# A change to a kernel

A Trainium2 kernel in Tile. Each change is traced through the code before it is run; then its result is given, and at the end why.

## The inputs

From the reference program:

~~~python
D_MODEL = 1024
BATCH = 1
SEQ = 512
DEPTH = 2
GRID_W = 64
CTX_LEN = 256
NA_HEAD_DIM = 64
NA_HEADS = (D_MODEL // 2) // NA_HEAD_DIM
NA_WIDTH = NA_HEADS * NA_HEAD_DIM
NA_KH = 8
NA_KW = 16
ML_HEAD_DIM = 128
ML_HEADS = (D_MODEL // 2) // ML_HEAD_DIM
ML_WIDTH = ML_HEADS * ML_HEAD_DIM
ML_CHUNK = 128
ML_GATE_CAP = 15.0
AB_IN_WIDTH = 3 * NA_WIDTH + 4 * ML_WIDTH + 4 * ML_HEADS
RW_HEAD_DIM = 64
RW_HEADS = D_MODEL // RW_HEAD_DIM
RW_DECAY_LORA = 64
RW_AAA_LORA = 64
RW_GATE_LORA = 160
RW_GN_EPS = 64e-5
D_FF = 4 * D_MODEL
ROPE_BASE = 10000.0
NORM_EPS = 1e-6
DEPTH_2 = 1
GLA_HEADS = 4
GLA_DK = 64
GLA_DV = 128
GLA_KEY = GLA_HEADS * GLA_DK
GLA_VAL = GLA_HEADS * GLA_DV
GLA_RANK = 16
GLA_CHUNK = 64
GATE_NORMALIZER = 16.0
POOL_WINDOWS = (2, 4, 8, 16)
POOL_GROUPS = 4
POOL_CH = 128
POOL_WIDTH = POOL_GROUPS * POOL_CH
N_BRANCHES = 2
N_EXPERTS = 16
D_EXPERT = 1024
EC_CAPACITY = 2
EPS = 1e-6
CTX_COLS = (GLA_KEY, GLA_VAL, GLA_RANK, GLA_RANK)
def setup_inputs(seed=0):
    out = dict(first_inputs(seed))
    for name, value in second_inputs(seed + 1).items():
        if name != "x":
            out[name + "_2"] = value
    return out
def setup_inputs(seed=0):
    import zlib
    import numpy as np
    out = dict(_drawn_inputs(seed))
    spreads = {}
    factors = {'na_q_norm': 8.0,
     'na_k_norm': 8.0,
     'na_rpb': 8.0,
     'ml_head_norm': 8.0,
     'rw_w1': 8.0,
     'rw_w2': 8.0,
     'rw_a0': 7.735,
     'rw_lnx_w': 6.684,
     'rw_lnx_b': 8.0,
     'ctx_2': 5.042,
     'c_ctx_2': 6.586,
     'ada_b_2': 3.948,
     'norm1_g_2': 8.0,
     'norm2_g_2': 8.0,
     'b_decay_2': 8.0,
     'gla_norm_g_2': 8.0,
     'pool_scale_2': 3.976,
     'final_norm_g_2': 2.858}
    for name, (base, spread) in spreads.items():
        noise = np.random.default_rng([zlib.crc32(name.encode()), seed]).standard_normal(out[name].shape)
        drawn = base * np.exp(spread * noise) if base else spread * noise
        out[name] = jnp.asarray(drawn.astype(out[name].dtype))
    for name, factor in factors.items():
        out[name] = (out[name] * factor).astype(out[name].dtype)
    return out
~~~

## The kernel

This version passes the check below. Parts that the changes do not touch are left out, as marked.

~~~python
import math
from contextlib import ExitStack
from functools import partial
import numpy as np
import concourse.bass as bass
import concourse.tile as tile
from concourse import mybir
F32 = mybir.dt.float32
F32R = mybir.dt.float32r
F16 = mybir.dt.float16
BF = mybir.dt.bfloat16
AF = mybir.ActivationFunctionType
ALU = mybir.AluOpType
AX = mybir.AxisListType
PSUM = bass.MemoryType.PSUM
T = 512
TC = 256
TT = T + TC
D = 1024
KD = D // 128
# ... lines 21 to 41 left out
        self.parts, self.at, self.n = [], {}, 0
# ... lines 43 to 46 left out
        self.at[name] = (self.n, self.n + a.shape[1])
# ... lines 48 to 82 left out
def constants_rw():
# ... lines 84 to 86 left out
    up, low = t[None, :] > q[:, None], t[None, :] < q[:, None]
# ... lines 88 to 177 left out
def layout(v):
# ... lines 179 to 194 left out
    for i, n in enumerate("rkv"):
        o["rw_" + n] = chunk_w(v["rw_w_rkv"][0][i])
    for n in ("w1", "a1"):
# ... lines 198 to 203 left out
    o["rw_g2"] = np.stack([g2[:128], np.concatenate([g2[128:]] * 3 + [np.zeros((32, D), g2.dtype)])])
    o["rw_o"] = chunk_w(v["rw_w_o"][0])
    o["ada2"] = np.ascontiguousarray(v["ada_w_2"][0].T).reshape(48, 128, D)
    c = np.stack([v["c"][0], v["c_ctx"], v["c_2"][0], v["c_ctx_2"]]).reshape(2, 2, 1, D).transpose(0, 2, 1, 3)
    o["cond"] = np.ascontiguousarray(np.broadcast_to(c, (2, 128, 2, D)))
# ... lines 209 to 221 left out
    for n in ("gate", "up", "down"):
        o["e_" + n] = chunk_e(v[f"w_{n}_e_2"][0])
    o["slots"] = np.ascontiguousarray(np.broadcast_to(np.arange(T, dtype=np.float32), (128, T)))
    for i in range(2):
        o[f"mlp1_{i}"] = chunk_w(v["mlp_w1"][i])
# ... lines 227 to 232 stand in the diff
AB_ORDER = """
d00 d01 d02 p00 d10 p01 p02 d11 p03 a0a a0b a0c a0d a0e a0f d12 a0g a0h a0i d20 a0j p10 d21 a0k a0l p11 d22
p12 g p13 a1a a1b a1c a1d d30 a1e a1f a1g p20 a1h a1i d31 a1j p21 a1k p22 a1l p23 a2a a2b a2c a2d a2e a2f a2g
a2h a2i a2j d32 a2k m00 p30 m01 p31 p32 a2l m02 p33 a3a a3b a3c a3d m03 a3e a3f a3g a3h a3i a3j a3k a3l m10 h0
# ... lines 237 to 240 left out
class Kern:
    def __init__(self, ctx, tc, ins, at, taps=None):
        self.tc, self.nc, self.i, self.taps = tc, tc.nc, ins, taps or {}
        self.cat, self.pat, self.cabt, self.crwt, self.crwh, self.cb2t = at
        self.n = 0
        self.tb = 6
        e = ctx.enter_context
        self.const = e(tc.tile_pool(name="const", bufs=1, reuse_waits="tile"))
# ... lines 249 to 251 left out
        self.small = e(tc.tile_pool(name="small", bufs=2, reuse_waits="tile"))
        nc = self.nc
        nca, npa = ins["consts"].shape[1], ins["params"].shape[1]
        self.P = self.const.tile([128, npa], F32, name="params")
        nc.sync.dma_start(self.P, ins["params"])
        self.C = self.const.tile([128, nca], F32, name="consts")
        nc.scalar.dma_start(self.C, ins["consts"])
# ... lines 259 to 265 left out
        self.ada = {}
    def open_w(self):
# ... lines 268 to 271 left out
        self.ps = e(tc.tile_pool(name=self.uid("ps"), bufs=4, space=PSUM, reuse_waits="tile"))
        self.acc = e(tc.tile_pool(name=self.uid("acc"), bufs=2, space=PSUM, reuse_waits="tile"))
    def open_x(self, width):
        tc = self.tc
        self.xw = width
        self.xst, self.wts = ExitStack(), ExitStack()
        if width:
            self.xp = self.xst.enter_context(tc.tile_pool(name=self.uid("xp"), bufs=KD, side="right", reuse_waits="tile"))
        self.wraw = self.wts.enter_context(tc.tile_pool(name=self.uid("wraw"), bufs=3, side="right", reuse_waits="tile"))
        self.wspl = self.wts.enter_context(tc.tile_pool(name=self.uid("wspl"), bufs=2, side="right", reuse_waits="tile"))
    def close_x(self):
        self.wts.close()
        self.xst.close()
    def close_w(self):
        self.close_x()
        self.wst.close()
    def xtile(self, name):
        return self.xp.tile([128, self.xw], F32, tag="x", name=self.uid(name))
    def load_x(self, eng):
        self.x = [self.xtile("x") for k in range(KD)]
        for k in range(KD):
            eng.dma_start(self.x[k], self.i["xT"][k])
# ... lines 294 to 299 left out
    def uid(self, s):
        self.n += 1
        return f"{s}_{self.n}"
# ... lines 303 to 305 left out
            self.nc.sync.dma_start(o if idx is None else o[idx], ap)
    def bank(self, name="b"):
        return self.ps.tile([128, 512], F32, tag="ps", name=self.uid(name))
# ... lines 309 to 316 stand in the diff
        sl = self.const.tile([128, 4, 8], F32, name="silu_c")
        nc.scalar.activation(sl, src, AF.Silu)
        self.cc = self.const.tile([128, 8, 32], F32, name="cc")
# ... lines 320 to 322 left out
    def ada_param(self, j, pool, wtile):
        nc = self.nc
        out = self.ada[0, j] = self.const.tile([128, 8, 2], F32, name=f"ada0_{j}")
        b = self.p("ada_b0")[:, 8 * j:8 * j + 8]
        r = {}
        def products(h, i):
            if i == 0:
                r[h] = pool.tile([128, 512], F32, tag="adar", name=self.uid("adar"), bufs=2)
            pr = self.wide("adar")[:, :512]
# ... lines 332 to 342 left out
        def columns(h):
# ... lines 344 to 348 left out
            nc.vector.scalar_tensor_tensor(o, o, 1.0 if j in (1, 4) else 0.0,
                                           b[:, 4 * h:4 * h + 4, None].to_broadcast([128, 4, 2]),
                                           op0=ALU.add, op1=ALU.add)
        return [[partial(products, h, 0), partial(products, h, 1), partial(columns, h)] for h in range(2)]
    def ada_side(self, layer, pool):
        nc = self.nc
        cb = pool.tile([128, 2, D], F32, name="condb", bufs=1)
# ... lines 356 to 380 stand in the diff
        nc.sync.dma_start(w, src)
        h = self.wspl.tile([128, n], F32R, tag="wh", name=self.uid("wh"))
        l = self.wspl.tile([128, n], F32R, tag="wl", name=self.uid("wl"))
        self.split(w, h, l, nc.gpsimd)
        return h, l
    def dense(self, ps, w, act, parts, k0=0, first=True, last=True):
        nc = self.nc
        h, l = w
        nk = h.shape[1] // 128
# ... lines 390 to 397 stand in the diff
        n = srcs[0].shape[1]
        ws = ws or [self.load_w(src, n) for src in srcs]
        ps = [self.wide(name) for _ in srcs]
        for k in range(n // 128):
            for p, w in zip(ps, ws):
                self.dense(p, [t[:, 128 * k:128 * k + 128] for t in w], act, parts, k0=k, first=(k == 0), last=(k == n // 128 - 1))
        return ps
    def rstd_cols(self, ss, n, scale, nrows=128):
        nc = self.nc
        v = self.small.tile([128, 8], F32, tag="rs_v", name=self.uid("rsv"))[:nrows, :n]
        y = self.small.tile([128, 8], F32, tag="rs_y", name=self.uid("rsy"))[:nrows, :n]
        nc.vector.tensor_scalar(v, ss, scale, 1e-6, op0=ALU.mult, op1=ALU.add)
        self.rsqrt(y, v, self.small.tile([128, 12], F32, tag="rs_t", name=self.uid("rst"))[:nrows, :n], cols=True)
        return y
    def rsqrt(self, y, v, t, cols=False):
# ... lines 413 to 416 left out
        else:
            nc.scalar.activation(t, v, AF.Ln)
            nc.scalar.activation(y, t, AF.Exp, scale=-0.5)
# ... lines 420 to 423 left out
    def squares_add(self, acc, x, k, parts, tmp, eng=None):
        lo, hi = parts[0][0], parts[-1][1]
        if k == 0:
            self.nc.scalar.activation(acc[:, lo:hi], x[:, lo:hi], AF.Square)
            self.nc.scalar.activation(self.warm, acc[:, :1], AF.Sqrt)
            return
        sq = tmp("sq")
        self.nc.scalar.activation(sq[:, lo:hi], x[:, lo:hi], AF.Square)
        eng = self.nc.vector if eng is None or k == KD - 1 else eng
        eng.tensor_tensor(acc[:, lo:hi], acc[:, lo:hi], sq[:, lo:hi], op=ALU.add)
    def rstd_tokens(self, acc, parts):
        nc = self.nc
        pc, t = self.bank("ssc"), 0
        for a, b in parts:
            for c in range(a, b, 128):
                nc.tensor.matmul(pc[:, 2 * t:2 * t + 2], acc[:, c:c + 128], self.ones[:, :2], start=True, stop=True)
                t += 1
        return self.rstd_cols(pc[:, 0:2 * t:2], t, 1.0 / D)
    def rstd_banks(self, y, parts):
        out, t = [], 0
        for a, b in parts:
            r = self.bank("rstd")[:, :b - a]
            for c in range(0, b - a, 128):
                self.nc.tensor.transpose(r[:, c:c + 128], y[:, t:t + 1].to_broadcast([128, 128]), self.ident)
                t += 1
            out.append(r)
        return out
    def modulate(self, tiles, sh, sc1, parts, pool):
        nc = self.nc
        r = self.rstd_banks(self.y, parts)
        out = []
        for k in range(KD):
            t = pool.tile([128, TT], F32, tag="tmp", name=self.uid("modt"), bufs=self.tb)
            h = pool.tile([128, TT], F32R, tag="ah", name=self.uid("ah"), bufs=KD)
            l = pool.tile([128, TT], F32R, tag="al", name=self.uid("al"), bufs=KD)
            for q, (a, b) in enumerate(parts):
                nc.vector.scalar_tensor_tensor(t[:, a:b], tiles[k][:, a:b], sc1[:, k, q:q + 1], r[q],
                                               op0=ALU.mult, op1=ALU.mult)
                nc.scalar.activation(h[:, a:b], t[:, a:b], AF.Identity, bias=sh[:, k, q:q + 1])
                nc.vector.scalar_tensor_tensor(l[:, a:b], t[:, a:b], sh[:, k, q:q + 1], h[:, a:b].bitcast(F32),
# ... lines 464 to 473 stand in the diff
        sh, sc, gt = (self.ada[layer, j] for j in (3, 4, 5))
        with tc.tile_pool(name=f"mlp{layer}", bufs=2, reuse_waits="tile") as pool:
            side = self.ada_side(layer + 1, pool)
# ... lines 477 to 502 stand in the diff
                    nc.sync.dma_start(self.x[k][:, T:], self.i["ctx2T"][k])
            for g in range(4):
                hid = up(g)
                if g == 3:
                    acc = tmp("acc")
                for f in range(KD):
# ... lines 509 to 521 stand in the diff
            def sqt(name):
                return pool.tile([128, TT], F32, tag="sq", name=self.uid(name), bufs=2)
            acc = pool.tile([128, TT], F32, name="acc", bufs=1)
            for k in range(KD):
                self.squares_add(acc, self.x[k], k, PARTS, sqt)
            self.y = self.rstd_tokens(acc, PARTS)
# ... lines 528 to 534 left out
                if late:
                    late()
                b()
                late = c
# ... lines 539 to 545 stand in the diff
            self.CB = {n: cab[:, a:b] for n, (a, b) in self.cabt.items()}
            qs8 = cp.tile([128, 1], F32, name="qn8")
            nc.vector.tensor_scalar(qs8, self.p("qn"), 0.125, None, op0=ALU.mult)
            act = self.modulate(self.x, self.ada[0, 0], self.ada[0, 1], PARTS, pool)
            def wside():
                return self.wraw.tile([128, 1024], F32, tag="wraw", name=self.uid("wada"))
            side = []
            for j in (2, 4, 3, 5):
                (a, b, c), (d, e, f) = self.ada_param(j, pool, wside)
                side += [a, b, partial(in_turn, d, c), e, f]
            cat = [self.xtile("cat") for f in range(8)]
            wi = self.i["ab_in"]
            first = dict(zip((0, 4), self.dense_pair("pqkv", [wi[0], wi[4]], act, PARTS)))
            def proj(f, name):
                if f in first:
                    return first.pop(f)
                ps = self.wide(name)
                self.dense(ps, self.load_w(wi[f], 1024), act, PARTS)
                if side and f != 8:
                    side.pop(0)()
# ... lines 566 to 568 left out
            def tmp(name):
                return pool.tile([128, TT], F32, tag="tmp", name=self.uid(name), bufs=6)
# ... lines 571 to 575 left out
            def gates():
                t = [num("gt").rearrange("p c t -> p (c t)")[:, :TT] for _ in range(4)]
                two = kw("gt").rearrange("p d c t -> p d (c t)")
                self.ml_gates(proj(28, "pg"), cp, t + [two[:, 0, :], two[:, 1, :]])
            def na_proj(f):
                st = {}
                def dense(g):
                    ps = proj(4 * g + f, "pqkv")
                    if g == 2:
                        vf = st["v"] = tmp("vf")
                        nc.scalar.activation(vf[:, :T].rearrange("p (c r) -> p r c", r=8),
                                             ps[:, :T].rearrange("p (r c) -> p r c", r=8), AF.Copy)
                        nc.scalar.activation(vf[:, T:], ps[:, T:], AF.Copy)
                        return
                    raw = pj("qk")
                    nc.vector.tensor_copy(raw[:, :T].rearrange("p (c r) -> p r c", r=8),
                                          ps[:, :T].rearrange("p (r c) -> p r c", r=8))
                    nc.scalar.activation(raw[:, T:], ps[:, T:], AF.Copy)
                    sq = tmp("sq")
                    nc.scalar.activation(sq, raw, AF.Square)
                    st[g] = (raw, sq)
# ... lines 597 to 606 left out
                def scale(g):
# ... lines 608 to 650 left out
            def na_attn(f):
                q, k, vt = na.pop(f)
                bias = []
# ... lines 654 to 696 left out
            def ml_proj(h):
                st = {}
                def qk(j):
                    ps = proj(12 + 4 * j + h, "pml")
                    raw = st[j] = pj("qkraw")
                    scale = 1.0 if j == 0 else 128.0 ** -0.5
# ... lines 703 to 709 left out
                def values():
# ... lines 711 to 728 left out
                    for s0, ns in ((0, 4), (4, 2)):
# ... lines 730 to 733 left out
                        nc.scalar.activation(vt[:, s0:s0 + ns, :128],
                                             pt[:, :128 * ns].rearrange("p (s d) -> p s d", d=128), AF.Copy)
# ... lines 736 to 748 left out
            for f in range(4):
                for n, l in zip("dpm", (*na_proj(f), ml_proj(f))):
                    steps.update({f"{n}{f}{i}": step for i, step in enumerate(l)})
            attn, ends = {}, {}
            def run(t):
# ... lines 754 to 760 left out
                elif t[0] == "h":
                    ends[f] = self.ml_head(f, ml.pop(f), num, tmp, cat[4 + f])
                elif t[0] == "e":
                    ends[f]()
                elif t[0] == "s":
                    for step in side[:]:
                        step()
                else:
                    steps[t]()
            for t in AB_ORDER.split():
# ... lines 771 to 791 stand in the diff
        gi, lf, b, m = (t[:64] for t in tiles[2:])
        nc.sync.dma_start(rst, self.i["c_rst"])
        gb = cp.tile([128, 1], F32, name="gb15")
        nc.vector.tensor_scalar(gb, self.p("gateb"), 1.0 / 15, None, op0=ALU.mult)
        nc.scalar.activation(th, ps, AF.Tanh, scale=1.0 / 15, bias=gb)
        nc.vector.tensor_scalar(gi, th[:64], 15.0, None, op0=ALU.mult)
        nc.scalar.activation(lf, th[64:], AF.Exp, scale=-15.0)
        nc.scalar.activation(lf, lf, AF.Ln, bias=1.0)
# ... lines 800 to 811 left out
        nc.vector.tensor_tensor(u[:64], b, m, op=ALU.subtract)
        nc.vector.tensor_tensor(gi, gi, b, op=ALU.subtract)
# ... lines 814 to 822 left out
        nc.vector.tensor_tensor(wi.rearrange("p (c t) -> p c t", t=128), u[:64].rearrange("p (c t) -> p c t", t=128),
                                ms[:, :, None].to_broadcast([64, 6, 128]), op=ALU.add)
        nc.scalar.activation(wi, wi, AF.Exp)
        nc.scalar.activation(m, m, AF.Exp, scale=-1.0)
# ... lines 827 to 833 left out
        for name, src in (("u", u[:64]), ("cv", gi), ("wi", wi), ("em", m), ("ws", b)):
# ... lines 835 to 842 left out
        for d, last in ((0, 127), (1, 0)):
# ... lines 844 to 846 left out
    def ml_head(self, h, qkv, ntile, tmp, out):
# ... lines 848 to 865 left out
        for c0, n in (seg[1], seg[0]):
            lo, w = 128 * c0, 128 * n
# ... lines 868 to 878 left out
        st = [None, None]
# ... lines 880 to 905 left out
        ss = self.small.tile([128, 8], F32, tag="hss", name=self.uid("hss"))
# ... lines 907 to 922 left out
        def finish():
            for c0, n in seg:
                lo, w = 128 * c0, 128 * n
# ... lines 926 to 931 left out
    def rw_mixer(self):
        nc, tc = self.nc, self.tc
        sh, sc, gt = (self.ada[1, j] for j in (0, 1, 2))
        LAT = PARTS[:1]
        with ExitStack() as st:
            cp = st.enter_context(tc.tile_pool(name="rw_c", bufs=1, reuse_waits="tile"))
# ... lines 938 to 940 left out
            C = {n: crw[:, a:b] for n, (a, b) in self.crwt.items()}
            crh = cp.tile([128, self.i["c_rwh"].shape[1]], F16, name="crwh")
            nc.sync.dma_start(crh, self.i["c_rwh"])
            H = {n: crh[:, a:b] for n, (a, b) in self.crwh.items()}
# ... lines 945 to 948 left out
            with tc.tile_pool(name="rw1", bufs=2, reuse_waits="tile") as pool:
# ... lines 950 to 953 left out
                def shift(k):
# ... lines 955 to 968 left out
                def tiles(i, parts, out):
                    lo, hi = parts[0][0], parts[-1][1]
# ... lines 971 to 973 left out
                        t = pool.tile([128, TT], F32, tag="tmp", name=self.uid("xs"), bufs=self.tb)
                        h = pool.tile([128, TT], F32R, tag="ah", name=self.uid("xh"), bufs=NX)
                        l = pool.tile([128, TT], F32R, tag="al", name=self.uid("xl"), bufs=NX)
# ... lines 977 to 987 left out
                class Stream:
# ... lines 989 to 991 left out
                    def step(st, n=KD):
                        for _ in range(n):
                            next(st.gen, None)
                        return st.act
# ... lines 996 to 998 left out
                def project(act, w, nf, parts):
                    first = self.dense_pair("rp", [w[0], w[1]], act, parts) if nf > 1 else []
# ... lines 1001 to 1008 left out
                    t = pool.tile([128, TT], F32, tag="tmp", name=self.uid("keep"), bufs=self.tb)
# ... lines 1010 to 1013 left out
                    t = pool.tile([128, TT], F32, tag="tmp", name=self.uid("fac"), bufs=self.tb)
# ... lines 1015 to 1032 left out
                for f, ps in project(act, self.i["rw_k"], KD, PARTS):
                    t = keep("k", f, ps, 0, TT)
                    sq = pool.tile([128, TT], F32, tag="tmp", name=self.uid("sqk"), bufs=self.tb)
# ... lines 1036 to 1064 left out
                for f, ps in project(act, self.i["rw_g1"], 2, LAT):
                    t = pool.tile([128, TT], F32, tag="tmp", name=self.uid("tg"), bufs=self.tb)[:, :T]
# ... lines 1067 to 1069 left out
                    else:
                        nc.scalar.activation(tx[:96], t[:96], AF.Copy)
                        nc.vector.tensor_tensor(tx[32:64], t[32:64], tx[32:64].bitcast(F32), op=ALU.subtract)
                g2 = self.load_w(self.i["rw_g2"][0], D)
                w = self.wraw.tile([128, D], F32, tag="wraw", name=self.uid("w"))
                nc.sync.dma_start(w, self.i["rw_g2"][1])
                gx = self.wspl.tile([128, D], F32R, tag="wh", name=self.uid("wh"))
                nc.scalar.activation(gx[:96], w[:96], AF.Copy)
                nc.vector.tensor_tensor(gx[64:96], w[64:96], gx[64:96].bitcast(F32), op=ALU.subtract)
                for f in range(KD):
                    pg = self.bank("g")
                    c = slice(128 * f, 128 * f + 128)
                    for n, (w, t) in enumerate(((g2[0], th), (g2[0], tl), (g2[1], th), (gx[:96], tx[:96]))):
# ... lines 1083 to 1085 left out
            with ExitStack() as s2:
                pool = s2.enter_context(tc.tile_pool(name="rw2", bufs=2, reuse_waits="tile"))
                self.ps = s2.enter_context(tc.tile_pool(name="ps2", bufs=1, space=PSUM, reuse_waits="tile"))
                self.rw_scan(pool, C, H, spill, (tw, ta, ends))
            self.open_w()
            with tc.tile_pool(name="rw3", bufs=2, reuse_waits="tile") as pool:
# ... lines 1092 to 1094 left out
                ws = [self.load_w(wo[f], 1024) for f in range(2)]
                for k in range(KD):
# ... lines 1097 to 1103 left out
                    self.split(t, h, l)
                    act.append((h, l))
                for k in range(KD):
                    nc.sync.dma_start(self.x[k][:, :T], spill["x"][k][:, :T])
# ... lines 1108 to 1114 stand in the diff
                    else:
# ... lines 1116 to 1123 stand in the diff
        keep = {KD - 2: ends[0], KD - 1: ends[1]}
        def diag(n, c=12, dt=F32):
            t = pool.tile([128, c, 2, 64], dt, name=n, bufs=1)
            nc.gpsimd.memset(t, 0.0)
            return t
        per = dict(
            half=pool.tile([128, 6, 8], F32, name="half", bufs=1),
            bt=diag("bd"), kt=[diag(f"kd{i}") for i in range(3)],
            ak=[diag(f"ak{i}", 4) for i in range(NAK)], at=[diag(f"ad{i}", 4) for i in range(NAK)],
            vx=[diag(f"vx{i}", 4) for i in range(6)], td=[diag(f"td{i}") for i in range(NTD)],
            hi=[diag(f"hi{i}", dt=F16) for i in range(2)], zb=[diag(f"zb{i}", dt=F16) for i in range(2)], lo=diag("lo", dt=F16),
            V=[pool.tile([128, 13, 64], F16, name=f"V{l}", bufs=1) for l in range(1, 6)],
            C=C, H=H, tw=tw, ta=ta, pool=pool, n=0)
        half = per["half"]
        for j, n in enumerate(("w00", "w01", "a00", "a01", "k_a")):
# ... lines 1139 to 1144 left out
        for t in per["V"]:
            nc.vector.tensor_copy(t, H["eye2"][:, None, :].to_broadcast([128, 13, 64]))
# ... lines 1147 to 1174 left out
        def chain(hd, dirs, yb):
# ... lines 1176 to 1181 left out
            for n in range(12):
                ps = self.pbank("c") if n > 1 else None
                for z in range(2):
                    c, last = order[z][n], order[z][n - 1]
# ... lines 1186 to 1194 left out
                for z in range(2):
                    c, last = order[z][n], order[z][n - 1]
# ... lines 1197 to 1205 left out
        def readout(hd, yb):
# ... lines 1207 to 1214 left out
            sq = role("sq", T)
# ... lines 1216 to 1236 left out
        heads, sts, outs, ys = {}, {}, {}, {}
# ... lines 1238 to 1262 left out
    def rw_pre(self, j, hd, per):
# ... lines 1264 to 1281 left out
        step = slice(None, None, 1 if z == 0 else -1)
        nc.vector.tensor_tensor_scan(cs[:, step], H["rst"], sg[:, step], 0.0, op0=ALU.mult, op1=ALU.add)
        nc.scalar.activation(sg, cs, AF.Exp, scale=0.5 * EC)
        nc.scalar.activation(cs, cs, AF.Exp, scale=-0.5 * EC)
# ... lines 1286 to 1328 left out
        st.update(ar=ar, bt=bt, kt=kt, pc=pc, vx=hd["vx"])
    def rw_gram(self, st, per):
        nc, pool = self.nc, per["pool"]
        z, ar, bt = st["z"], st["ar"], st["bt"]
        C, H, lo = (per[n] for n in ("C", "H", "lo"))
        hi, zb = per["hi"][st["j"] % 2], per["zb"][st["j"] % 2]
# ... lines 1335 to 1368 left out
    def rw_inverse(self, st, per):
        nc, pool = self.nc, per["pool"]
        H, lo, V = (per[n] for n in ("H", "lo", "V"))
        hi, zb = per["hi"][st["j"] % 2], per["zb"][st["j"] % 2]
# ... lines 1373 to 1391 left out
        for l in range(1, 6):
# ... lines 1393 to 1395 left out
            def parts(t, x):
# ... lines 1397 to 1430 left out
                nc.tensor.matmul(o, H["id"], H["eye2"], start=False, stop=True)
# ... lines 1432 to 1436 left out
                nc.tensor.matmul(o, H["id"], X[:, c, :], start=False, stop=True)
# ... lines 1438 to 1443 left out
    def rw_out(self, st, per, yb):
        nc, pool = self.nc, per["pool"]
        z, ar, kt, ba, td, pc = (st[n] for n in ("z", "ar", "kt", "ba", "td", "pc"))
        C = per["C"]
# ... lines 1448 to 1458 left out
        KB, AQ, bh, ak, at = {}, {}, {}, {}, {}
        def wide(a):
            return 128 if a < 8 else 64
# ... lines 1462 to 1557 left out
    def second_block(self, out):
        with ExitStack() as st:
            pool = st.enter_context(self.tc.tile_pool(name="rt", bufs=1, reuse_waits="tile"))
# ... lines 1561 to 1564 left out
    def expert_tiles(self, st, name, n):
        pool = st.enter_context(self.tc.tile_pool(name=name, bufs=1, reuse_waits="tile"))
        self.ew += [pool.tile([128, 4, 512], F32, name=f"{name}{i}") for i in range(n)]
    def expert_loads(self):
        n = 0
        for p in range(8):
            for name in ("gate", "up", "down"):
                for hf in range(2):
                    if (p, name, hf) == (7, "down", 1):
                        break
                    for kq in range(2):
                        for h in range(2):
                            src = self.i["e_" + name][2 * p + h, hf, kq]
# ... lines 1578 to 1583 left out
        for c in range(2):
            for j, w in enumerate(ws):
                src = self.i["e_down"][14 + j % 2, 1, j // 2].rearrange("p (k n) -> p k n", k=4)
# ... lines 1587 to 1594 left out
    def router(self, pool, dram):
        nc = self.nc
        sh, sc = self.ada[2, 3], self.ada[2, 4]
# ... lines 1598 to 1619 left out
    def route(self, pl, tmp):
# ... lines 1621 to 1629 left out
        def wide(a):
            return a.to_broadcast([128, 4, 16])
# ... lines 1632 to 1646 left out
    def b2_mixer(self, outer):
# ... lines 1648 to 1650 left out
        LAT = PARTS[:1]
        sh, sc, gt = (self.ada[2, j] for j in (0, 1, 2))
        with ExitStack() as st:
# ... lines 1654 to 1656 left out
            cp = left.enter_context(tc.tile_pool(name="b2_c", bufs=1, reuse_waits="tile"))
            cb = cp.tile([128, self.i["c_b2"].shape[1]], F32, name="cb2")
            nc.sync.dma_start(cb, self.i["c_b2"])
            C = {n: cb[:, a:b] for n, (a, b) in self.cb2t.items()}
# ... lines 1661 to 1666 left out
            pool = left.enter_context(tc.tile_pool(name="b2", bufs=2, reuse_waits="tile"))
            right = ExitStack()
            wide = right.enter_context(tc.tile_pool(name="b2w", bufs=2, side="right", reuse_waits="tile"))
# ... lines 1670 to 1677 left out
            first = dict(enumerate(self.dense_pair("p2", [wi[0], wi[1]], act, PARTS)))
# ... lines 1679 to 1689 left out
            def mm():
                return wide.tile([128, TT], F32, tag="tmp", name=self.uid("mm"), bufs=3)[:, :T]
# ... lines 1692 to 1739 left out
            late = st.enter_context(tc.tile_pool(name="b2l", bufs=2, side="right", reuse_waits="tile"))
            def halves(src):
                l = late.tile([128, T], F32R, tag="al", name=self.uid("l2"), bufs=KD)
                h = late.tile([128, T], F32R, tag="ah", name=self.uid("h2"), bufs=KD)
                self.split(src, h, l)
                return h, l
            def tmp(name):
                return late.tile([128, T], F32, tag="tmp", name=self.uid(name), bufs=3)
# ... lines 1748 to 1752 left out
            xl = outer.enter_context(tc.tile_pool(name="xl", bufs=KD, reuse_waits="tile"))
# ... lines 1754 to 1774 left out
            acc = late.tile([128, T], F32, name="acc", bufs=1)
# ... lines 1776 to 1789 left out
    def pool_group(self, g, u, C, pool):
        nc = self.nc
        W = 64 + 16
# ... lines 1793 to 1798 left out
        lo, hi = 0, W
        for i in range(g + 1):
            n = buf("bx")
            n3 = n.rearrange("p (r c) -> p r c", r=8)
            if i == 0:
                nc.vector.tensor_tensor(n3[:, :, 1:W], b3[:, :, :W - 1], b3[:, :, 1:W], op=ALU.add)
                lo, hi = 1, W
            else:
# ... lines 1807 to 1809 left out
                lo, hi = lo + d, hi - d
# ... lines 1811 to 1816 left out
        lo, hi = 0, 16
        for i in range(min(g + 1, 3)):
            n = rbuf()
            if i == 0:
                nc.vector.tensor_tensor(n[:, 1:16], o[:, :15], o[:, 1:16], op=ALU.add)
                lo = 1
            else:
                d = 1 << (i - 1)
                nc.vector.tensor_tensor(n[:, lo + d:hi - d], o[:, lo:hi - 2 * d], o[:, lo + 2 * d:hi], op=ALU.add)
                lo, hi = lo + d, hi - d
# ... lines 1827 to 1833 left out
    def gla_pair(self, f, q, k, vt, rr, sg, C, wd, pool, e):
# ... lines 1835 to 1839 left out
        st = {}
        def decays(z):
# ... lines 1842 to 1854 left out
            step = slice(None, None, 1 if z == 0 else -1)
            nc.vector.tensor_tensor_scan(cs[:, step], C["rst"], ls[:, step], 0.0,
                                         op0=ALU.mult, op1=ALU.add)
            mid, last = (31, 63) if z == 0 else (32, 0)
# ... lines 1859 to 1921 left out
        def gated():
            ot = st["ot"]
            sq = pool.tile([128, 8, 128], F32, tag="boxr", name=self.uid("osq"), bufs=2)
            nc.scalar.activation(sq, ot, AF.Square)
            ss = self.small.tile([128, 8], F32, tag="gss", name=self.uid("gss"))
# ... lines 1927 to 1938 left out
    def moe(self):
        nc, tc = self.nc, self.tc
        LAT = PARTS[:1]
        sh, gt, sc1, aff = self.ada[2, 3], self.ada[2, 5], self.sc2, self.aff
        self.close_x()
        with ExitStack() as st:
            cp = st.enter_context(tc.tile_pool(name="moe_c", bufs=1, reuse_waits="tile"))
            pool = st.enter_context(tc.tile_pool(name="moe", bufs=1, reuse_waits="tile"))
            self.expert_tiles(st, "ewm", NEW[2])
            once = ExitStack()
            op = once.enter_context(tc.tile_pool(name="ewo", bufs=1, reuse_waits="tile"))
# ... lines 1950 to 1969 left out
            first = cp.tile([16, 64], F32, name="first")
# ... lines 1971 to 1997 left out
            def tmp(name):
                self.odd = not self.odd
                return (tok("ea") if self.odd else tok("xg", n=D + 1, p=pool))[:, :T]
# ... lines 2001 to 2014 left out
                t = self.acc.tile([128, 2, 512], F32, tag="acc", name=self.uid(name))
                return [t[:, 0, :], t[:, 1, :]]
            for p in range(8):
# ... lines 2018 to 2024 left out
                for hf in range(2):
                    matmuls(xT, pg, hf)
                    if p == hf == 0:
                        once.close()
                        later = st.enter_context(tc.tile_pool(name="moel", bufs=1, reuse_waits="tile"))
# ... lines 2030 to 2043 left out
                if p == 7:
                    acc = tok("sqa", n=T)
# ... lines 2046 to 2062 left out
    def final(self, out):
        nc, tc = self.nc, self.tc
        with tc.tile_pool(name="fin", bufs=2, reuse_waits="tile") as pool:
# ... lines 2066 to 2072 left out
    for step in steps:
        step()
def program(tc, ins, out, at, taps=None):
# ... lines 2076 to 2091 left out
    ins = {n: nc.dram_tensor(n, a.shape, mybir.dt.from_np(a.dtype), kind="ExternalInput").ap()
           for n, a in arrays.items()}
# ... lines 2094 to 2099 left out
~~~

## The check

Each version is built for the chip and then run in the instruction-level simulator with its race detector on. The run must end, and the outputs must be finite and agree with the reference within bounds. A version can fail by a data race, a semaphore race, a deadlock, NaN or inf, wrong values, a read of memory that it has not written, or a refusal by the build. The simulator fills memory that was never written with NaN and refuses most reads of bytes that still belong to an earlier tile. Tile gives a tile its slot at its first write; tiles of one tag take their slots in the order in which the code first writes them, while other ready work may be reordered; a deadlock over slots is found when the kernel is built.

## Change 1, to the kernel above

~~~diff
--- before.py
+++ after.py
@@ -227,6 +227,7 @@
         o[f"mlp2_{i}"] = chunk_w2(v["mlp_w2"][i], 8)
     return o
 PARTS = ((0, T), (T, TT))
+SHIFTED = {1: ((0, T // 2), (T // 2, T + 2, T)), 2: ((0, T), (T, TT + 2))}
 NTD = 2
 FILL = (2, 2, 2, 2, 2, 2, 2, 2, 2, 2, 2, 2, 2, 2)
 NAK = 1
@@ -309,8 +310,8 @@
     def pbank(self, tag, bufs=1):
         tag = dict(c='b').get(tag, tag)
         return self.ps.tile([128, 512], F32, tag=tag, name=self.uid(tag), bufs=dict(b=2,d=3).get(tag, bufs))
-    def wide(self, name="a"):
-        return self.acc.tile([128, TT], F32, tag="acc", name=self.uid(name))
+    def wide(self, name="a", n=TT):
+        return self.acc.tile([128, n], F32, tag="acc", name=self.uid(name))
     def cond(self):
         nc = self.nc
         src = self.p("cond").rearrange("p (c k) -> p c k", c=4)
@@ -356,25 +357,25 @@
         nc.sync.dma_start(cb, self.i["cond"][layer - 1])
         nc.scalar.activation(cb, cb, AF.Silu)
         bias = self.p("ada_b_20" if layer == 2 else f"ada_b{layer}")
-        def step(j, f):
-            n = 2 if j < 2 else 1
-            if f == 0:
+        def step(j, f, q, n, st={}):
+            if f == q == 0:
                 self.ada[layer, j] = self.const.tile([128, 8, 2], F32, name=f"ada{layer}_{j}")
             out = self.ada[layer, j]
-            w = pool.tile([128, D], F32, tag="wside", name=self.uid("wside"), bufs=2)
-            nc.sync.dma_start(w, self.i[f"ada{layer}"][8 * j + f])
-            for q in range(n):
-                o = pool.tile([128, D], F32, tag="side", name=self.uid("side"), bufs=1)
-                nc.vector.scalar_tensor_tensor(o, w, 1.0, cb[:, q, :], op0=ALU.mult, op1=ALU.mult, accum_out=out[:, f, q:q + 1])
-            if f == 7:
+            if q == 0:
+                st["w"] = pool.tile([128, D], F32, tag="wside", name=self.uid("wside"), bufs=2)
+                nc.sync.dma_start(st["w"], self.i[f"ada{layer}"][8 * j + f])
+            o = pool.tile([128, D], F32, tag="side", name=self.uid("side"), bufs=1)
+            nc.vector.scalar_tensor_tensor(o, st["w"], 1.0, cb[:, q, :], op0=ALU.mult, op1=ALU.mult, accum_out=out[:, f, q:q + 1])
+            if f == 7 and q == n - 1:
                 nc.vector.scalar_tensor_tensor(out[:, :, :n], out[:, :, :n], 1.0 if j in (1, 4) else 0.0,
                                                bias[:, 8 * j:8 * j + 8, None].to_broadcast([128, 8, n]),
                                                op0=ALU.add, op1=ALU.add)
-        return [lambda j=j, f=f: step(j, f) for j in (1, 0, 2, 4, 3, 5) for f in range(8)]
+        parts = {j: 2 if j < 2 else 1 for j in range(6)}
+        return [partial(step, j, f, q, parts[j]) for j in (1, 0, 2, 4, 3, 5) for f in range(8) for q in range(parts[j])]
     def split(self, src, hi, lo, eng=None):
         nc = self.nc
         nc.scalar.activation(hi, src, AF.Copy)
-        (eng or nc.vector).tensor_tensor(lo, src, hi.bitcast(F32), op=ALU.subtract)
+        return (eng or nc.vector).tensor_tensor(lo, src, hi.bitcast(F32), op=ALU.subtract)
     def load_w(self, src, n):
         nc = self.nc
         w = self.wraw.tile([128, n], F32, tag="wraw", name=self.uid("w"))
@@ -390,8 +391,9 @@
         for k in range(nk):
             ah, al = act[k0 + k]
             for q, (ww, aa) in enumerate(((h, ah), (h, al), (l, ah))):
-                for a, b in parts:
-                    nc.tensor.matmul(ps[:, a:b], ww[:, 128 * k:128 * k + 128], aa[:, a:b],
+                for a, b, *at in parts:
+                    at = at[0] if at else a
+                    nc.tensor.matmul(ps[:, at:at + b - a], ww[:, 128 * k:128 * k + 128], aa[:, a:b],
                                      start=(first and k == 0 and q == 0),
                                      stop=(last and k == nk - 1 and q == 2))
     def dense_pair(self, name, srcs, act, parts, ws=None):
@@ -464,10 +466,28 @@
                                                op0=ALU.add, op1=ALU.subtract)
             out.append((h, l))
         return out
+    def open_scaled(self):
+        self.ast = ExitStack()
+        self.actp = self.ast.enter_context(self.tc.tile_pool(name=self.uid("act"), bufs=KD, side="right", reuse_waits="tile"))
+        self.act = []
+    def scaled(self, layer, k, parts):
+        nc = self.nc
+        sh, sc = self.ada[layer, 3], self.ada[layer, 4]
+        n, x = parts[-1][1], self.x[k]
+        h, l = (self.actp.tile([128, n + 2], F32R, tag=tag, name=self.uid(tag)) for tag in ("ah", "al"))
+        c = sh[:, k, :] if len(parts) == 2 else sh[:, k, 0:1].to_broadcast([128, 2])
+        nc.scalar.activation(h[:, n:], c, AF.Copy)
+        nc.vector.tensor_tensor(l[:, n:], c, h[:, n:].bitcast(F32), op=ALU.subtract)
+        for q, (a, b) in enumerate(parts):
+            nc.scalar.activation(h[:, a:b], x[:, a:b], AF.Copy, scale=sc[:, k, q:q + 1])
+            nc.vector.scalar_tensor_tensor(l[:, a:b], x[:, a:b], sc[:, k, q:q + 1], h[:, a:b].bitcast(F32),
+                                           op0=ALU.mult, op1=ALU.subtract)
+        self.act.append((h, l))
     def residual(self, x, ps, gt, f, parts):
         for q, (a, b) in enumerate(parts):
-            self.nc.vector.scalar_tensor_tensor(x[:, a:b], ps[:, a:b], gt[:, f, q:q + 1], x[:, a:b],
-                                                op0=ALU.mult, op1=ALU.add)
+            ins = self.nc.vector.scalar_tensor_tensor(x[:, a:b], ps[:, a:b], gt[:, f, q:q + 1], x[:, a:b],
+                                                      op0=ALU.mult, op1=ALU.add)
+        return ins
     def mlp(self, layer, parts):
         nc, tc = self.nc, self.tc
         lo, hi = parts[0][0], parts[-1][1]
@@ -477,26 +497,51 @@
             self.tb = 5
             def tmp(name):
                 return pool.tile([128, TT], F32, tag="tmp", name=self.uid(name), bufs=self.tb)
-            act = self.modulate(self.x, sh, sc, parts, pool)
             w1, w2 = self.i[f"mlp1_{layer}"], self.i[f"mlp2_{layer}"]
-            first = self.dense_pair("up", [w1[0], w1[1]], act, parts)
+            np_ = len(parts)
+            rn = pool.tile([128, TT], F32, name="rn", bufs=1)
+            def norm_cols():
+                self.y = self.rstd_tokens(self.ss, parts)
+            def norm_rows():
+                for (a, b), r in zip(parts, self.rstd_banks(self.y, parts)):
+                    nc.scalar.activation(rn[:, a:b], r, AF.Copy)
+            between = {(0, 2): norm_cols, (1, 1): norm_rows}
+            def shifted(f):
+                ps = self.wide("up", TT + 2)
+                w = self.load_w(w1[f], 1024)
+                for k in range(0, KD, 2) if f < 2 else (0,):
+                    n = 2 if f < 2 else KD
+                    self.dense(ps, [t[:, 128 * k:128 * (k + n)] for t in w], self.act, SHIFTED[np_], k0=k,
+                               first=(k == 0), last=(k + n == KD))
+                    if (f, k // 2) in between:
+                        between[f, k // 2]()
+                return ps
+            def relu(ps, u):
+                b = self.small.tile([128, 2], F32, tag="shift", name=self.uid("shift"), bufs=4)
+                nc.vector.tensor_copy(b, ps[:, TT:TT + 2])
+                if np_ == 2:
+                    nc.vector.tensor_tensor(u, ps[:, :TT], rn, op=ALU.mult)
+                else:
+                    for p, a in ((0, 0), (T, T // 2)):
+                        nc.vector.tensor_tensor(u[:, a:a + T // 2], ps[:, p:p + T // 2], rn[:, a:a + T // 2], op=ALU.mult)
+                for q, (p, e) in enumerate(parts):
+                    nc.scalar.activation(u[:, p:e], u[:, p:e], AF.Relu, bias=b[:, q:q + 1])
+            first = [shifted(f) for f in range(2)]
+            def beside(ins, n=1):
+                with tc.issue_after(ins.ins):
+                    for _ in range(min(n, len(side))):
+                        side.pop(0)()
             def up(g):
                 hid = []
                 for f in range(8 * g, 8 * g + 8):
-                    if first:
-                        ps = first.pop(0)
-                    else:
-                        ps = self.wide("up")
-                        self.dense(ps, self.load_w(w1[f], 1024), act, parts)
+                    ps = first.pop(0) if first else shifted(f)
                     u = pool.tile([128, TT], F32, tag="tmp", name=self.uid("u"), bufs=self.tb)
                     h = pool.tile([128, TT], F32R, tag="hh", name=self.uid("hh"), bufs=10)
                     l = pool.tile([128, TT], F32R, tag="hl", name=self.uid("hl"), bufs=10)
-                    nc.scalar.activation(u[:, lo:hi], ps[:, lo:hi], AF.Relu)
+                    relu(ps, u)
                     nc.vector.tensor_tensor(u[:, lo:hi], u[:, lo:hi], u[:, lo:hi], op=ALU.mult)
-                    self.split(u[:, lo:hi], h[:, lo:hi], l[:, lo:hi])
+                    beside(self.split(u[:, lo:hi], h[:, lo:hi], l[:, lo:hi]))
                     hid.append((h, l))
-                    if side:
-                        side.pop(0)()
                 return hid
             if layer == 1:
                 for k in range(KD):
@@ -509,13 +554,13 @@
                     w = self.load_w(w2[g, f], 1024)
                     ps = self.wide("dn")
                     self.dense(ps, w, hid, parts)
-                    self.residual(self.x[f], ps, gt, f, parts)
+                    ins = self.residual(self.x[f], ps, gt, f, parts)
                     if g == 3:
                         self.squares_add(acc, self.x[f], f, PARTS, tmp, nc.gpsimd)
-                    if side:
-                        side.pop(0)()
+                    beside(ins, 2 if g < 2 else 1)
             self.y = self.rstd_tokens(acc, PARTS)
             self.tb = 6
+        self.ast.close()
     def ab_mixer(self):
         nc, tc = self.nc, self.tc
         with tc.tile_pool(name="ab_s", bufs=2, reuse_waits="tile") as pool:
@@ -539,7 +584,8 @@
             late()
         with ExitStack() as st:
             cp = st.enter_context(tc.tile_pool(name="ab_c", bufs=1, reuse_waits="tile"))
-            pool = self.abp = st.enter_context(tc.tile_pool(name="ab", bufs=2, reuse_waits="tile"))
+            heads = ExitStack()
+            pool = self.abp = heads.enter_context(tc.tile_pool(name="ab", bufs=2, reuse_waits="tile"))
             nab = self.i["c_ab"].shape[1]
             cab = cp.tile([128, nab], F32, name="cab")
             nc.sync.dma_start(cab, self.i["c_ab"])
@@ -771,21 +817,27 @@
                 run(t)
             for f in range(8):
                 self.tap("cat", cat[f], f)
+            heads.close()
+            pool = st.enter_context(tc.tile_pool(name="abo", bufs=KD, reuse_waits="tile"))
+            def tmp(name):
+                return pool.tile([128, TT], F32, tag="tmp", name=self.uid(name), bufs=6)
+            tmp("sq")
             act2 = []
             for f in range(8):
-                h = pool.tile([128, TT], F32R, tag="ah", name=self.uid("ch"), bufs=KD)
-                l = pool.tile([128, TT], F32R, tag="al", name=self.uid("cl"), bufs=KD)
+                h = pool.tile([128, TT], F32R, tag="ah", name=self.uid("ch"))
+                l = pool.tile([128, TT], F32R, tag="al", name=self.uid("cl"))
                 self.split(cat[f], h, l)
                 act2.append((h, l))
             self.load_x(nc.sync)
             wo = self.i["ab_out"]
-            acc = tmp("acc")
+            self.open_scaled()
+            acc = self.ss = self.actp.tile([128, TT], F32, name="ssq", bufs=1)
             for f in range(KD):
                 ps = self.wide("po")
                 self.dense(ps, self.load_w(wo[f], 1024), act2, PARTS)
                 self.residual(self.x[f], ps, self.ada[0, 2], f, PARTS)
+                self.scaled(0, f, PARTS)
                 self.squares_add(acc, self.x[f], f, PARTS, tmp, nc.gpsimd)
-            self.y = self.rstd_tokens(acc, PARTS)
     def ml_gates(self, ps, cp, tiles):
         nc = self.nc
         rst, th = tiles[:2]
@@ -1108,7 +1160,8 @@
                 def tmp(name):
                     return pool.tile([128, T], F32, tag="sq", name=self.uid(name), bufs=2)
                 first = self.dense_pair("ro", [wo[0], wo[1]], act, LAT, ws)
-                acc = pool.tile([128, T], F32, name="acc", bufs=1)
+                self.open_scaled()
+                acc = self.ss = self.actp.tile([128, TT], F32, name="ssq2", bufs=1)
                 for f in range(KD):
                     if first:
                         ps = first.pop(0)
@@ -1116,8 +1169,8 @@
                         ps = self.wide("ro")
                         self.dense(ps, self.load_w(wo[f], 1024), act, LAT)
                     self.residual(self.x[f], ps, gt, f, LAT)
+                    self.scaled(1, f, LAT)
                     self.squares_add(acc, self.x[f], f, LAT, tmp, nc.gpsimd)
-                self.y = self.rstd_tokens(acc, LAT)
     def rw_scan(self, pool, C, H, spill, small):
         nc = self.nc
         tw, ta, ends = small
~~~

### Trace

1. Hunks in order.
- `SHIFTED` is a new table of column ranges, optionally with a destination column.
- `wide` takes a width `n`; tag "acc", PSUM.
- `ada_side`: one step per (j, f, q) instead of per (j, f); tags "wside" and "side", the `ada` columns.
- `split` and `residual` return an instruction.
- `dense` writes `ps[:, at:at + b - a]`.
- `open_scaled` and `scaled` open a right-side pool with tags "ah" and "al" of [128, n + 2], list `self.act`.
- `mlp`: `modulate` goes; `rn`, `norm_cols`, `norm_rows`, `shifted`, `relu` and `beside` come in, with tag "shift" in `small`.
- `ab_mixer`: pool "ab" moves to `heads`, closed before the new pool "abo"; `self.ss` is in the right-side pool; the `rstd_tokens` call goes.
- `rw_mixer`: the same use of `open_scaled`, `self.ss` and `scaled`; its `rstd_tokens` call goes.

2. PSUM shape. `wide("up", TT + 2)` is 770 fp32, 3080 bytes; the older 768 is 3072. Both fill two 2 KiB banks, so two "acc" slots take four banks and four "ps" tiles the other four. For two parts, (0, 512) goes to the first bank and (512, 770) to columns 512..769 of the second, 258 wide. For one part, (0, 256) goes to 0..255, and (256, 514, 512) has `at` = 512, so again 512..769. No matmul crosses a bank.

Could one part's `start` clear the other's bits? The PSUM page of the Trainium skill has the first matmul clear its whole bank in the written quadrants. Each part has its own bank in both layouts, so neither clears the other.

3. Accumulation flags in `shifted`. For f = 0, k = 0, 2, 4, 6 with n = 2; slices are 0:256, 256:512, 512:768, 768:1024, and `nk` = 2 with `k0` = 0, 2, 4, 6. `first` holds only at k = 0, `last` at 6 + 2 = 8. Inside, `start` also needs inner k = 0 and q = 0, so one start per part. For f = 2, k takes 0 only, n = 8, one call with both flags. `between` keys (0, 2) and (1, 1) are met at k = 4 of f = 0 and k = 2 of f = 1; for later f the key is (f, 0), absent. The small matmuls and transposes inserted there write "ps" banks, not the open "acc" banks.

4. The algebra. The old input was x·r·sc + sh; the new product is (W·(x·sc))·r + W·sh. r varies by token, so it can come out of the sum over channels. `scaled` puts sh in columns n and n + 1. With n = 768, act columns 768, 769 land in PSUM 768, 769. With n = 512, act columns 512, 513 land at 512 + 256 = 768, 769. `b` reads `ps[:, TT:TT + 2]`, exactly these. In `relu` for one part, (p, a) = (0, 0) and (512, 256) restore token order, each 256 wide. Then Relu(u + b[q]) by part. Values agree up to rounding, and the high/low split is kept with the same three products.

5. Are the bytes behind `c` written? For two parts, layer 0, `ada[0, 3]` is [128, 8, 2], both columns filled by `columns`. For layer 1, j = 3 has one part, so only column 0 is computed; `c` is then `sh[:, k, 0:1].to_broadcast([128, 2])`, which never reads column 1. The scale uses `q` = 0 only. `n:` and the parts together cover all n + 2 columns, so the matmuls read no unwritten bytes. The flush of the layer-0 side steps lies in left-out order lines, but `ada[0, 2]` has the same source and is needed at the same place; (2, 4, 3, 5) leaves 4 and 3 after it. The "s" branch runs every step still in `side`; where "s" stands is not printed.

6. Side steps by count. j = 1, 0 give 16 each, the other four 8 each: 64. `up` pops 32; `dn` pops 2 for 16 tiles, then 1 for 16: up to 48. 80 covers 64, so layer 1's parameters are complete by the end of `mlp(0)`. `st` is a default evaluated once per `ada_side`, and q = 1 directly follows q = 0 of its f, so `st["w"]` is the right tile. The closing add runs at f = 7, q = n − 1, after all 8n columns.

7. `beside` orders the side multiply behind an earlier vector instruction. Could that close a cycle? `ins` comes before the steps in program order, and depends on PE and activation work that does not read the new `ada` columns. The edge runs forward and is on one engine.

8. Order of the norm. `self.ss` lives in `actp`, written by `squares_add` for f = 0..7 before `mlp`; f = 0 starts it with a write. For layer 1 only 0..511 are written and `rstd_tokens(self.ss, LAT)` reads no more. `rn` is written in the same ranges before the first `relu` in code, since both `first` chains end earlier. `self.y` is now set inside `mlp` and read by `norm_rows`; at the end of `mlp` it is set anew for the next block. f = 0 and f = 1 hold both "acc" slots while `rn` is made, but that path uses "ps" banks only, so it waits on no "acc" release.

9. Residuals overwrite `self.x[f]` in `mlp` after `scaled` took its copy. `act` is read by all 32 up tiles and its eight slots per tag are each used once; no slot is asked for twice, which leaves nothing to block on. `self.ast.close()` comes after the last use, and the right-side stack has "act" above `wspl`, so the nesting is proper on the printed lines. On the left, `heads` sits above `cp`, closes, then "abo" enters. Pools opened in left-out lines 566 to 575 cannot be checked.

10. `tmp("sq")` alone makes a tile nobody writes. A slot is given at first write, so it takes none and blocks none of the six.

11. Operands. `activation(..., AF.Copy, scale=sc[:, k, q:q + 1])`: the ScalarE page of the Trainium skill lets scale be a [128, 1] pointer operand. The vector multiply in `relu` has one PSUM input and one SBUF input, within the limit of one PSUM tensor input. GpSimd gets `squares_add` on SBUF only. F32R outputs are written by the same engines as in `modulate`.

12. Space in `mlp(0)`. Left pool: cb 8192, wside 8192, side 4096, tmp 15360, hh and hl 61440, rn 3072, in all 100352. Right, with x 768 wide: xp 24576, wraw 12288, wspl 16384, act 16 × 3080 = 49280 (49664 if padded to 32 bytes), ssq 3072, in all 105600 to 105984. Together about 201.5 KiB of roughly 208, leaving some 6.5 KiB for `const`, `small` and unseen pools. The widths of `params` and `consts` are not printed, so the total cannot be formed. Growth over the former version is about 6.3 to 6.7 KiB. In `ab_mixer`, "abo" needs 22 × 3072 = 67584 after "ab", which held those tags and more, is released.

13. Weighing. Indices, flags and counts close on printed lines, and so does write-before-read, but for the flush of the side steps. The main open matter is space in `mlp(0)`, which would be a refusal by the build. The riskiest new access is the read of columns 768, 769, closed by (T // 2, T + 2, T) and the writes to `h[:, n:]` and `l[:, n:]`. The forecast is a pass, with space as the main doubt.

Verdict before the run: it passes the check (chance of passing: 79 in 100).

### Result

The version passed the check. It also gave the right result on a Trainium2 chip.

## Why change 1 passed

A near version read memory that it had not written, or went out of bounds:

~~~text
RuntimeError: Attempt to read data for sbuf tensor rn_5150 (id: 650) accessed memory that's potentially conflicting with
  - ch_914_4547 (line 823, 
~~~

From that version to this one (the hunks that bear on the fault; 5 others are left out):

~~~diff
--- before.py
+++ after.py
@@ -505,5 +506,5 @@
                 for (a, b), r in zip(parts, self.rstd_banks(self.y, parts)):
                     nc.scalar.activation(rn[:, a:b], r, AF.Copy)
-            between = {(0, 4): norm_cols, (1, 1): norm_rows}
+            between = {(0, 2): norm_cols, (1, 1): norm_rows}
             def shifted(f):
                 ps = self.wide("up", TT + 2)
@@ -526,8 +527,13 @@
                 for q, (p, e) in enumerate(parts):
                     nc.scalar.activation(u[:, p:e], u[:, p:e], AF.Relu, bias=b[:, q:q + 1])
+            first = [shifted(f) for f in range(2)]
+            def beside(ins, n=1):
+                with tc.issue_after(ins.ins):
+                    for _ in range(min(n, len(side))):
+                        side.pop(0)()
             def up(g):
                 hid = []
                 for f in range(8 * g, 8 * g + 8):
-                    ps = shifted(f)
+                    ps = first.pop(0) if first else shifted(f)
                     u = pool.tile([128, TT], F32, tag="tmp", name=self.uid("u"), bufs=self.tb)
                     h = pool.tile([128, TT], F32R, tag="hh", name=self.uid("hh"), bufs=10)
~~~

The most fragile access is the read of `rn` in `relu`. `rn` is filled only by `norm_rows`, which `between` calls under key (1, 1): inside `shifted(1)`, after its k = 2 products. `first = [shifted(f) for f in range(2)]` runs both chains before `up` reaches its first `relu`, so the write precedes every read in program order, and Tile builds its dependency from that order.

The near version has `ps = shifted(f)` inside the loop. At f = 0 it traces `shifted(0)` and then `relu`, whose multiply reads `rn` before `shifted(1)` has traced any write. The message names exactly this: a read of `rn_5150` meets bytes tied to `ch_914_4547`, a tile that `ab_mixer` writes and whose pool is closed by then (pool "abo" in the passing version). The rule, from the check and the message, is that the simulator refuses most reads of bytes that still belong to an earlier tile, this one included.

The near version also has key (0, 4). If its loop, not printed, is the one of the passing version, then with k = 0, 2, 4, 6, `k // 2` is 0 to 3, so `norm_cols` would never run and `norm_rows` would take an old `self.y`. That second fault lay behind the first and was not run; (0, 2) is met at k = 4, ahead of (1, 1). The passing version has neither.

The trace in hindsight. Step 8 decided it: "`rn` is written in the same ranges before the first `relu` in code". Step 3 adds that both keys are met, at k = 4 of f = 0 and k = 2 of f = 1.

One number is loose. Step 12 says growth is "about 6.3 to 6.7 KiB". The act tiles take 49280 or 49664 bytes against 49152 before, and `rn` with `ssq` adds 6144, so growth outside `small` is 6272 or 6656 bytes: 6.1 or 6.5 KiB. The four "shift" tiles in `small` add 32 bytes, or 128 if padded to 32 bytes each, for 6.2 or 6.6 KiB. The other sums recount.

Steps 5, 9 and 12 leaned on left-out lines: where the "s" token stands, unseen pools, the constant widths. The result settles the space doubt, the main one, and the flush of the side steps.

To carry over. When a tile's producer is hooked into a later trip of a loop, check that the first consumer is traced after that trip, and that each hook key lies in the range the loop really counts.
